# A change to a kernel

A Trainium2 kernel in Tile. Each change is traced through the code before it is run; then its result is given, and at the end why.

## The inputs

From the reference program:

~~~python
D_MODEL = 1024
BATCH = 1
SEQ = 1024
DEPTH = 1
N_MIXERS = 2
N_HYENA_LAYERS = (DEPTH + N_MIXERS - 1) // N_MIXERS
N_NA_LAYERS = DEPTH // N_MIXERS
GRID_W = 64
RMS_EPS = 1e-6
HY_SHORT_CONV = 3
HY_EMB_DIM = 33
HY_N_BANDS = (HY_EMB_DIM - 1) // 2
HY_FILTER_WIDTH = 64
HY_FAST_DECAY_PCT = 0.3
HY_SLOW_DECAY_PCT = 1.5
HY_DECAY_TARGET = 1e-2
NA_HEADS = 16
NA_HEAD_DIM = D_MODEL // NA_HEADS
NA_KH = 8
NA_KW = 16
FFN_HIDDEN = -(-8 * D_MODEL // (3 * 256)) * 256
kernel_name = "hybrid_hyena_natten_encoder"
_drawn_inputs = setup_inputs
def setup_inputs(seed: int = 0) -> dict:
    key = jax.random.key(seed)
    ks = iter(jax.random.split(key, 40))
    nrm = lambda shape, scale: scale * jax.random.normal(next(ks), shape, jnp.float32)
    D, F, NH, NN = D_MODEL, FFN_HIDDEN, N_HYENA_LAYERS, N_NA_LAYERS
    base_decay = jnp.abs(jnp.linspace(math.log(HY_DECAY_TARGET) / HY_SLOW_DECAY_PCT,
                                      math.log(HY_DECAY_TARGET) / HY_FAST_DECAY_PCT, D, dtype=jnp.float32))
    return {
        "x": nrm((BATCH, SEQ, D), 1.0),
        "norm_mix": 1.0 + nrm((DEPTH, D), 0.02),
        "norm_ffn": 1.0 + nrm((DEPTH, D), 0.02),
        "norm_final": 1.0 + nrm((D,), 0.02),
        "hy_w_in": nrm((NH, D, 3 * D), D ** -0.5),
        "hy_b_in": nrm((NH, 3 * D), 0.02),
        "hy_conv_w": nrm((NH, HY_SHORT_CONV, 3 * D), HY_SHORT_CONV ** -0.5),
        "hy_conv_b": nrm((NH, 3 * D), 0.02),
        "hy_f_w1": nrm((NH, HY_EMB_DIM, HY_FILTER_WIDTH), HY_EMB_DIM ** -0.5),
        "hy_f_b1": nrm((NH, HY_FILTER_WIDTH), 0.02),
        "hy_f_w2": nrm((NH, HY_FILTER_WIDTH, HY_FILTER_WIDTH), HY_FILTER_WIDTH ** -0.5),
        "hy_f_b2": nrm((NH, HY_FILTER_WIDTH), 0.02),
        "hy_f_w3": nrm((NH, HY_FILTER_WIDTH, HY_FILTER_WIDTH), HY_FILTER_WIDTH ** -0.5),
        "hy_f_b3": nrm((NH, HY_FILTER_WIDTH), 0.02),
        "hy_f_freq": 1.0 + nrm((NH, HY_FILTER_WIDTH), 0.02),
        "hy_f_wout": nrm((NH, HY_FILTER_WIDTH, 2 * D), HY_FILTER_WIDTH ** -0.5),
        "hy_decay": base_decay * (1.0 + nrm((NH, 2, D), 0.05)),
        "hy_skip": nrm((NH, D), 0.5),
        "hy_w_out": nrm((NH, D, D), D ** -0.5),
        "hy_b_out": nrm((NH, D), 0.02),
        "na_w_qkv": nrm((NN, D, 3 * D), D ** -0.5),
        "na_b_qkv": nrm((NN, 3 * D), 0.02),
        "na_rpb": nrm((NN, NA_HEADS, 2 * NA_KH - 1, 2 * NA_KW - 1), 0.02),
        "na_w_o": nrm((NN, D, D), D ** -0.5),
        "na_b_o": nrm((NN, D), 0.02),
        "ffn_w_gate": nrm((DEPTH, D, F), D ** -0.5),
        "ffn_w_up": nrm((DEPTH, D, F), D ** -0.5),
        "ffn_w_down": nrm((DEPTH, F, D), F ** -0.5),
    }
def setup_inputs(seed=0):
    import zlib
    import numpy as np
    out = dict(_drawn_inputs(seed))
    spreads = {}
    factors = {'norm_mix': 3.148,
     'norm_ffn': 12.898,
     'norm_final': 8.961,
     'hy_b_in': 3.52,
     'hy_conv_b': 3.364,
     'hy_f_b1': 8.0,
     'hy_f_b2': 8.0,
     'hy_f_b3': 8.0,
     'hy_f_freq': 8.0,
     'hy_decay': 3.354,
     'hy_b_out': 22.552}
    for name, (base, spread) in spreads.items():
        noise = np.random.default_rng([zlib.crc32(name.encode()), seed]).standard_normal(out[name].shape)
        drawn = base * np.exp(spread * noise) if base else spread * noise
        out[name] = __import__('jax').numpy.asarray(drawn.astype(out[name].dtype))
    for name, factor in factors.items():
        out[name] = (out[name] * factor).astype(out[name].dtype)
    return out
~~~

## The kernel

This version passes the check below. Parts that the changes do not touch are left out, as marked.

~~~python
from contextlib import ExitStack
import numpy as np
import concourse.bass as bass
import concourse.tile as tile
from concourse import mybir
from concourse.masks import make_identity
from concourse._compat import with_exitstack
F32 = mybir.dt.float32
F32R = mybir.dt.float32r
AF = mybir.ActivationFunctionType
ALU = mybir.AluOpType
AX = mybir.AxisListType
D = 1024
L = 1024
F = 2816
P = 128
NB = 8
TCKW = dict(schedule_with_timeline_sim=True)
POS = (0, 1, 3, 6, 4, 5, 7, 2)
KAPPA = float(np.sqrt(0.5))
EPS = 1e-6
MAGIC = 12582912.0
INV2PI = float(np.float32(1.0 / (2.0 * np.pi)))
PI_IN = float(np.nextafter(np.float32(np.pi), np.float32(0)))
def constants():
    m = np.arange(P)
    j = np.arange(NB)
    k = np.arange(P)
    n = NB * m[:, None] + j[None, :]
    num = (2 * k + 1)[None, None, :] * n[:, :, None]
    ang = np.pi * (num % 4096) / 2048.0
    c, s = np.cos(ang), np.sin(ang)
    fwd = np.stack([c, -s, s], axis=1).astype(np.float32)
    ct = np.transpose(c, (2, 1, 0)) / 1024.0
    st = np.transpose(s, (2, 1, 0)) / 1024.0
    inv = np.stack([ct, -st], axis=1).astype(np.float32)
    f32 = np.float32
    t = (np.arange(L, dtype=f32) / f32(L - 1)).astype(f32)
    w = (f32(2.0 * np.pi) * np.arange(L, dtype=f32) / f32(L)).astype(f32)
    b0, b1 = f32(1e-4), f32(15.0)
    step = (np.arange(16, dtype=f32) / f32(15)).astype(f32)
    bands = (b0 * (f32(1.0) - step) + b1 * step).astype(f32)
    bands[-1] = b1
    bw = (bands[None, :] * w[:, None]).astype(f32).astype(np.float64)
    feat = np.concatenate([t[:, None], np.cos(bw), -np.sin(bw)], axis=1).astype(f32)
    order = (NB * m[None, :] + j[:, None]).reshape(-1)
    fp = feat[order].T
    feat2 = np.concatenate([fp[:, :512], fp[:, 512:]], axis=0)
    negt = -t[n]
    return {
        "fwd": np.ascontiguousarray(fwd),
        "inv": np.ascontiguousarray(inv),
        "feat": np.ascontiguousarray(feat2),
        "negt": np.ascontiguousarray(negt),
    }
def packed(inputs, const):
    def diag2(w):
        n, c = w.shape
        o = np.zeros((2 * n, 2 * c), np.float32)
        o[:n, :c] = w
        o[n:, c:] = w
        return o
    def columns(v, n):
        return np.asarray(v).reshape(n, P).T
    i = {k: np.asarray(v)[0] for k, v in inputs.items() if k.startswith("hy_")}
    both = np.zeros((P, 2, P), np.float32)
    for h in range(2):
        for o in range(2):
            for n in range(64):
                both[h * 64 + n, h, o * 64 + n] = 1.0
    vec = [np.tile(np.asarray(inputs[k]).reshape(64), 2)[:, None] for k in
           ("hy_f_freq", "hy_f_b1", "hy_f_b2", "hy_f_b3")]
    return {
        "layer1": np.concatenate([const["feat"], diag2(i["hy_f_w1"])], axis=1),
        "layers": np.concatenate([diag2(i["hy_f_w2"]), diag2(i["hy_f_w3"])], axis=1),
        "both": both.reshape(P, 2 * P),
        "columns": np.concatenate(
            vec
            + [
                columns(i["hy_skip"], NB),
                columns(i["hy_b_in"], 24),
                columns(i["hy_conv_w"], 72),
                columns(i["hy_conv_b"], 24),
                const["negt"],
            ],
            axis=1,
        ),
    }
@with_exitstack
def hyena_ffn_kernel(ctx: ExitStack, tc: tile.TileContext, a: dict, out: bass.AP):
    nc = tc.nc
    V, S, G, T = nc.vector, nc.scalar, nc.gpsimd, nc.tensor
    xv = a["x"][0].rearrange("(m j) d -> m j d", j=NB)
    ov = out[0].rearrange("(m j) d -> m j d", j=NB)
    TERMS = ((0, 0), (0, 1), (1, 0))
    sb = ctx.enter_context(tc.tile_pool(name="sb", bufs=1))
    ps = ctx.enter_context(tc.tile_pool(name="ps", bufs=2, space=bass.MemoryType.PSUM))
    def mm_psum(name):
        return ps.tile([P, 1024], F32, tag="mm", name=name)
    def cv_psum(name):
        return ps.tile([P, 1024], F32, tag="cv", name=name)
    def slot(tag, name, shape=(1024,), dt=F32):
        return sb.tile([P, *shape], dt, tag=tag, name=name)
    def small(name, *shape, tag=None, bufs=1, dt=F32):
        return sb.tile([P, *shape], dt, tag=tag or name, name=name, bufs=bufs)
    def load(dst, src):
        return nc.sync.dma_start(dst, src).ins
    def split(hi, lo, src, eng=None):
        S.copy(hi, src)
        (eng or V).tensor_tensor(lo, src, hi.bitcast(F32), ALU.subtract)
    u2 = [
        [slot(f"u{part}{th}", f"u{part}{th}", (NB, 512), F32R) for th in range(2)]
        for part in "hl"
    ]
    def gemm(pt, w, k, first, last, halves=(0, 1)):
        for ti, (wi, ui) in enumerate(TERMS):
            for h in halves:
                T.matmul(
                    pt[:, h * 512 : (h + 1) * 512],
                    w[wi],
                    u2[ui][h][:, k, :],
                    start=first and ti == 0,
                    stop=last and ti == len(TERMS) - 1,
                )
    def low_dma(hi, lo, src):
        S.activation(lo, hi.bitcast(F32), AF.Copy, scale=-1.0)
        G.dma_start(lo.bitcast(F32), src, accum_op=ALU.add)
    def split_dma(hi, lo, src):
        S.copy(hi, src)
        low_dma(hi, lo, src)
    def split_y(i, src, eng=None):
        for th in range(2):
            split(u2[0][th][:, i, :], u2[1][th][:, i, :], src[:, th * 512 : (th + 1) * 512], eng)
    ident = small("ident", P)
    make_identity(nc, ident)
    ones = small("ones", 1)
    V.memset(ones, 1.0)
    epst = small("epst", 1)
    V.memset(epst, EPS)
    warm = small("warm", 1)
    S.sqrt(warm, ones)
    def rstd_of(ss, n, nm):
        w = small(nm, 3 * n, tag=f"rs{n}", bufs=2)
        rt, r0, q = (w[:, i * n : (i + 1) * n] for i in range(3))
        S.activation(rt, ss, AF.Sqrt, bias=epst)
        V.reciprocal(r0, rt)
        V.scalar_tensor_tensor(q, ss, EPS, r0, ALU.add, ALU.mult)
        V.scalar_tensor_tensor(q, q, -0.5, r0, ALU.mult, ALU.mult)
        V.scalar_tensor_tensor(r0, q, 1.5, r0, ALU.add, ALU.mult)
        return r0
    w_raw, w_hl = {}, {}
    w_count = [0]
    def w_load(n, tag="wt"):
        wt = slot(tag, f"wt{n}", (NB, P))
        load(wt, a["hy_w_in"][0][:, n * P : (n + 1) * P].rearrange("(k p) c -> p k c", p=P))
        w_raw[n] = wt
    def w_high(n):
        whl = slot(f"whl{w_count[0] % 2}", f"whl{n}", (2, NB, P), F32R)
        w_count[0] += 1
        S.copy(whl[:, 0], w_raw[n])
        w_hl[n] = whl[:, 0], whl[:, 1]
    def w_low(n):
        low_dma(*w_hl[n], w_raw.pop(n))
    def w_split(n):
        w_high(n)
        w_low(n)
    z_psum = {}
    def project(n, ks, halves=(0, 1)):
        if n not in z_psum:
            z_psum[n] = mm_psum(f"z{n}")
        for k in ks:
            gemm(z_psum[n], [x[:, k, :] for x in w_hl[n]], k, k == 0, k == NB - 1, halves)
    cp = small("cp", 140)
    cols2, cols, negt = cp[:, 0:12], cp[:, 12:132], cp[:, 132:140]
    beta = small("beta", 24)
    edge = small("edge", 24, 2)
    sums = small("sums", NB)
    fwd01 = slot("fwd01", "fwd01", (2, NB, P))
    fwd = [fwd01[:, 0], fwd01[:, 1], slot("fwd2", "fwd2", (NB, P))]
    mc = slot("ct_g", "mc")
    feat, w1 = mc[0:66, 0:512], mc[0:66, 512:640]
    w2, w3 = mc[:, 640:768], mc[:, 768:896]
    both = slot("ct_d", "both", (2, P))
    ark = slot("ab_d", "ark", (2, 1024))
    hnn = slot("ab_g", "hnn", (2, 1024))
    gmix = slot("x0", "gmix")
    xs = []
    for jp in range(4):
        xt = slot(("gg0", "gg1", "ss", "cr")[jp], f"xt{jp}", (2, 1024))
        xs += [xt[:, 0], xt[:, 1]]
    hyena = ExitStack()
    hyena.enter_context(
        tc.manual_schedule(
            engines={
                mybir.EngineType.PE,
                mybir.EngineType.DVE,
                mybir.EngineType.Activation,
                mybir.EngineType.Pool,
                mybir.EngineType.SP,
            }
        )
    )
    rows = slot("inv", "rows", (2, 1024))
    S.dma_start(rows[0:1, 0], a["norm_mix"])
    V.memset(rows[0:1, 1, 0:P], 1.0)
    load(xs[0], xv[:, 0, :])
    load(xs[1], xv[:, 1, :])
    load(cp, a["columns"])
    load(mc[0:66, 0:640], a["layer1"])
    load(xs[2], xv[:, 2, :])
    load(mc[:, 640:896], a["layers"])
    load(xs[3], xv[:, 3, :])
    w_load(16)
    load(xs[4], xv[:, 4, :])
    load(xs[5], xv[:, 5, :])
    w_load(8, "hs")
    load(xs[6], xv[:, 6, :])
    load(xs[7], xv[:, 7, :])
    def broadcast_gain():
        pt = cv_psum("gain")
        for h in range(2):
            c = slice(h * 512, (h + 1) * 512)
            T.matmul(pt[:, c], rows[0:1, 1, 0:P], rows[0:1, 0, c], start=True, stop=True)
        V.tensor_scalar(gmix, pt, 1.0, None, ALU.mult)
    xns, tps = {}, {}
    def square(j):
        S.activation(
            slot("sT", f"jk{j}"), xs[j], AF.Square, scale=1.0 / 32.0, accum_out=sums[:, j : j + 1]
        )
    rs = {}
    def rstd(j, n=1):
        r = rstd_of(sums[:, j : j + n], n, f"ra{j}")
        for q in range(n):
            rs[j + q] = r[:, q : q + 1]
    def scaled(j):
        xn = xns[j] = slot(("s0", "s1", "xz", "vz")[j % 4], f"xn{j}")
        V.scalar_tensor_tensor(xn, xs[j], rs[j], gmix, ALU.mult, ALU.mult)
    def turn_in(j):
        pt = (mm_psum if j in (0, 2) else cv_psum)(f"tp{j}")
        for k in range(NB):
            T.transpose(pt[:, k * P : (k + 1) * P], xns[j][:, k * P : (k + 1) * P], ident)
        tps[j] = pt.rearrange("p (k m) -> p k m", k=NB)
    def u_of(part, j):
        return u2[part][j // 4][:, :, j % 4 * P : (j % 4 + 1) * P]
    def u_high(j):
        S.copy(u_of(0, j), tps[j])
    def u_low(j):
        V.tensor_tensor(u_of(1, j), tps[j], u_of(0, j).bitcast(F32), ALU.subtract)
    def conv_params():
        bi, cw = cols[:, 0:24], [cols[:, 24 + 24 * i : 48 + 24 * i] for i in range(3)]
        V.tensor_tensor(beta, cw[0], cw[1], ALU.add)
        V.tensor_tensor(beta, beta, cw[2], ALU.add)
        V.tensor_tensor(beta, beta, bi, ALU.mult)
        V.tensor_tensor(beta, beta, cols[:, 96:120], ALU.add)
        V.scalar_tensor_tensor(edge[:, :, 0], cw[0], -1.0, bi, ALU.mult, ALU.mult)
        V.scalar_tensor_tensor(edge[:, :, 1], cw[2], -1.0, bi, ALU.mult, ALU.mult)
    mlp_psum = {}
    def half(t, li):
        return t[:, li // 2, li % 2 * 512 : (li % 2 + 1) * 512]
    def mlp_mm(li):
        pm = mlp_psum[li] = cv_psum(f"pmlp{li}")
        T.matmul(
            pm[:, 0:512],
            (w1, w2, w3)[li],
            feat if li == 0 else half(hnn, li - 1),
            start=True,
            stop=True,
        )
    turn = small("turn", 1)
    def mlp_turns(li):
        ar = half(ark, li)
        V.tensor_scalar(ar, mlp_psum[li][:, 0:512], cols2[:, li + 1 : li + 2], turn, ALU.add, ALU.mult)
    def mlp_sin(li):
        ar, kq = half(ark, li), half(ark, 3)
        V.tensor_scalar(kq, ar, MAGIC, None, ALU.add)
        V.scalar_tensor_tensor(ar, kq, MAGIC, ar, ALU.subtract, ALU.subtract)
        S.activation(half(hnn, li), ar, AF.Sin, scale=-2.0 * PI_IN)
    def both_mm():
        pm = mlp_psum[3] = cv_psum("pboth")
        for h in range(2):
            T.matmul(pm[:, h * 512 : (h + 1) * 512], both[:, h], half(hnn, 2), start=True, stop=True)
    def hs_parts():
        for h in range(2):
            c = slice(h * 512, (h + 1) * 512)
            pm = mlp_psum[3][:, c]
            S.copy(hs[:, c], pm)
            V.tensor_tensor(hs[64:128, c], pm[64:128], hs[64:128, c].bitcast(F32), ALU.subtract)
    def piece(n, lo, hi, ti):
        if n not in z_psum:
            z_psum[n] = mm_psum(f"z{n}")
        wi, ui = TERMS[ti]
        for k in range(NB):
            T.matmul(
                z_psum[n][:, lo:hi],
                w_hl[n][wi][:, k, :],
                u2[ui][lo // 512][:, k, lo % 512 : (hi - 1) % 512 + 1],
                start=k == 0 and ti == 0 and lo % 512 == 0,
                stop=k == NB - 1,
                skip_group_check=ti > 0 or lo % 512 > 0,
            )
    yd = ctx.enter_context(tc.tile_pool(name="yd", bufs=1, space=bass.MemoryType.DRAM))
    xb = yd.tile([P, NB, 1024], F32, tag="xb", name="xb")
    ydram = [yd.tile([P, 1024], F32, tag=f"yd{i}", name=f"yd{i}") for i in range(NB - 2)]
    def weights_of(n):
        return (cols[:, 24 + 24 * i + n : 25 + 24 * i + n] for i in range(3))
    def conv_base(z, n):
        _, w1_, _ = weights_of(n)
        S.activation(z, z_psum[n], AF.Identity, bias=beta[:, n : n + 1], scale=w1_)
    def conv_rest(z, n):
        w0, _, w2_ = weights_of(n)
        pt = z_psum.pop(n)
        for o, i, w in (
            (z[:, 128:1024], pt[:, 0:896], w0),
            (z[:, 0:896], pt[:, 128:1024], w2_),
            (z[:, 1:128], pt[:, 896:1023], w0),
            (z[:, 896:1023], pt[:, 1:128], w2_),
        ):
            V.scalar_tensor_tensor(o, i, w, o, ALU.mult, ALU.add)
        V.tensor_tensor(z[:, 0:1024:1023], z[:, 0:1024:1023], edge[:, n, :], ALU.add)
    tap_bufs = []
    n_tap = [0]
    def tap_buf():
        if not tap_bufs:
            two = slot("gg0", "taps", (2, 1024))
            tap_bufs.extend([two[:, 0], two[:, 1], slot("ct_g", "tap2")])
        n_tap[0] += 1
        return tap_bufs[(n_tap[0] - 1) % 3]
    second = {}
    def conv_dma(z, n, between=None):
        w0, _, w2_ = weights_of(n)
        pt = z_psum.pop(n)
        ta, tb = tap_buf(), tap_buf()
        S.activation(ta[:, 128:1024], pt[:, 0:896], AF.Copy, scale=w0)
        S.activation(ta[:, 1:128], pt[:, 896:1023], AF.Copy, scale=w0)
        S.copy(ta[:, 0:1], edge[:, n, 0:1])
        G.dma_start(z, ta, accum_op=ALU.add)
        if between:
            between()
        S.activation(tb[:, 0:896], pt[:, 128:1024], AF.Copy, scale=w2_)
        S.activation(tb[:, 896:1023], pt[:, 1:128], AF.Copy, scale=w2_)
        S.copy(tb[:, 1023:1024], edge[:, n, 1:2])
        second[n] = z, tb
    def second_tap(n):
        z, tb = second.pop(n)
        G.dma_start(z, tb, accum_op=ALU.add)
    def ab_tiles(tag, nm):
        ab = slot(tag, nm + "ab", (2, 2, 4, P))
        return ab[:, 0], ab[:, 1]
    def butterfly(av, bv, o, nm, packed=False):
        a23 = av[:, :, 3:1:-1] if packed else av[:, :, 2:4]
        b3 = 2 if packed else 3
        b2 = 3 if packed else 2
        om, op_ = (ALU.add, ALU.subtract) if packed else (ALU.subtract, ALU.add)
        of = o.rearrange("p r q c -> p (r q) c")
        af = av.rearrange("p r q c -> p (r q) c")
        bf = bv.rearrange("p r q c -> p (r q) c")
        ct = slot("ct_d", nm + "ct", (8, P))
        cc = ct[:, 0:4].rearrange("p (r q) c -> p r q c", r=2)
# ... lines 359 to 379 left out
        for q, kap in ((1, KAPPA), (5, -KAPPA)):
            V.scalar_tensor_tensor(
                o[:, :, q : q + 2], bv[:, :, 0:2], kap, av[:, :, 0:2], ALU.mult, ALU.add
            )
    def run(steps, n=None):
        for x in steps:
            if x == n:
                return
    def first_level(pt, av, bv, r):
        ar, br = (t[:, r].rearrange("p j c -> p (j c)") for t in (av, bv))
        S.copy(br, pt[:, 512:1024])
        V.tensor_tensor(ar, pt[:, 0:512], br, ALU.add)
        V.tensor_tensor(br, pt[:, 0:512], br, ALU.subtract)
    F_, Z_ = {}, {}
    class Filter:
        def __init__(f, i):
            f.i = i
            c = slice(i * P, (i + 1) * P)
            f.fw = small(f"fw{i}", 2, P, tag="fw")
            f.dc = small(f"dc{i}", 2, P, tag="dc", bufs=2)
            src = a["hy_f_wout"][0].rearrange("k (h d) -> k h d", h=2)[:, :, c]
            load(f.fw[0:64], src)
            load(f.fw[64:128], src)
            load(f.dc, a["hy_decay"][0][:, c].partition_broadcast(P))
            F_[i] = f
        def ready(f):
            i = f.i
            f.fwh = small(f"fwh{i}", 2, P, tag="fwh", bufs=2, dt=F32R)
            f.fwl = small(f"fwl{i}", 2, P, tag="fwl", bufs=2, dt=F32R)
            S.copy(f.fwh, f.fw)
            S.activation(f.dc, f.dc, AF.Abs)
            f.hw = slot("hw", f"hw{i}", (NB, 2, P))
        def window(f, j):
            S.activation(f.hw[:, j], f.dc, AF.Exp, scale=negt[:, j : j + 1])
        def low(f):
            V.tensor_tensor(f.fwl, f.fw, f.fwh.bitcast(F32), ALU.subtract)
        def windows(f):
            f.ready()
            f.low()
            for j in range(NB):
                f.window(j)
        def taps_mm(f):
            f.ph = []
            for hf in range(2):
                pt = cv_psum(f"ph{f.i}_{hf}")
                for jj in range(4):
                    j = 4 * hf + jj
                    o = pt[:, jj * 256 : (jj + 1) * 256]
                    js = slice(j * P, (j + 1) * P)
                    T.matmul(o, hs[:, js], f.fwh, start=True, stop=False)
                    T.matmul(o, hs[:, js], f.fwl, start=False, stop=True)
                f.ph.append(pt)
        def taps(f):
            for hf in range(2):
                hv = f.hw[:, 4 * hf : 4 * hf + 4].rearrange("p j h c -> p (j h c)")
                V.tensor_tensor(hv, f.ph[hf], hv, ALU.mult)
            V.memset(f.hw[0:1, 0, 1, :], 0.0)
        def spectrum_mm(f):
            f.pg = []
            for r in range(2):
                pt = cv_psum(f"pg{f.i}_{r}")
                for j in range(NB):
                    jj = (NB - j) % NB
                    o = pt[:, j * P : (j + 1) * P]
                    T.matmul(o, fwd[r][:, j, :], f.hw[:, j, 0, :], start=True, stop=False)
                    T.matmul(o, fwd[2 * r][:, jj, :], f.hw[:, jj, 1, :], start=False, stop=True)
                f.pg.append(pt)
        def first(f, r):
            if r == 0:
                f.av, f.bv = ab_tiles("ab_g", f"g{f.i}")
            first_level(f.pg[r], f.av, f.bv, r)
        def butterfly(f):
            f.gg = slot("gg1", f"gg{f.i}", (2, NB, P))
            return butterfly(f.av, f.bv, f.gg, f"g{f.i}")
        def absolute(f):
            f.hv = f.hw.rearrange("p j h c -> p (j h c)")
            S.activation(f.hv, f.hv, AF.Abs)
        def norm(f):
            f.l1 = l1s[:, f.i % 2]
            for n in (1024, 512, 256):
                V.tensor_tensor(f.hv[:, 0:n], f.hv[:, 0:n], f.hv[:, n : 2 * n], ALU.add)
            V.tensor_tensor(f.l1, f.hv[:, 0:128], f.hv[:, 128:256], ALU.add)
    class Block:
        pass
    blocks = [Block() for _ in range(NB)]
    l1s = slot("junk", "l1s", (4, P))
    def x1_base(b):
        z = blocks[b]
        z.xz = slot("xz", f"xz{b}")
        conv_base(z.xz, 8 + b)
    def x1_rest(b):
        conv_rest(blocks[b].xz, 8 + b)
    def v_conv(b, between=None):
        z = blocks[b]
        z.vz = slot("vz", f"vz{b}")
        conv_base(z.vz, 16 + b)
        conv_dma(z.vz, 16 + b, between)
    def x0_conv(b, last=False):
        z = blocks[b]
        z.x0 = slot("vz" if last else "x0", f"x0{b}")
        conv_base(z.x0, b)
        if last:
            conv_rest(z.x0, b)
        else:
            conv_dma(z.x0, b)
    def signal(b):
        z = blocks[b]
        z.s = slot(f"s{b % 2}", f"sig{b}")
        V.tensor_tensor(z.s, z.vz, z.xz, ALU.mult)
    def turn_signal(b):
        z = blocks[b]
        z.pst = cv_psum(f"pst{b}")
        for j in range(NB):
            T.transpose(z.pst[:, j * P : (j + 1) * P], z.s[:, j * P : (j + 1) * P], ident)
    def turned_signal(b):
        z = blocks[b]
        z.sT = slot("sT", f"sT{b}", (NB, P))
        S.copy(z.sT.rearrange("p j c -> p (j c)"), z.pst)
    def forward_mm(b):
        z = blocks[b]
        z.pp = []
        for r in range(2):
            pt = cv_psum(f"pp{b}_{r}")
            for j in range(NB):
                T.matmul(
                    pt[:, j * P : (j + 1) * P], fwd[r][:, j, :], z.sT[:, j, :], start=True, stop=True
                )
            z.pp.append(pt)
    def forward_first(b, r):
        z = blocks[b]
        if r == 0:
            z.av, z.bv = ab_tiles("ab_d", f"s{b}")
        first_level(z.pp[r], z.av, z.bv, r)
    def forward_rest(b):
        z = blocks[b]
        z.ss = slot("ss", f"ss{b}", (2, NB, P))
        return butterfly(z.av, z.bv, z.ss, f"s{b}")
    def pointwise(b):
        z, gg = blocks[b], F_[b].gg
        z.cr = slot("cr", f"cr{b}", (2, NB, P))
        V.tensor_tensor(z.cr, z.ss[:, 0:1].broadcast_to([P, 2, NB, P]), gg[:, ::-1], ALU.mult)
        V.tensor_tensor(z.ss[:, 0], z.ss[:, 1], gg[:, 0], ALU.mult)
        V.scalar_tensor_tensor(z.ss[:, 1], z.ss[:, 1], -1.0, gg[:, 1], ALU.mult, ALU.mult)
        V.tensor_tensor(z.cr, z.cr, z.ss, ALU.add)
    def inverse(b):
        z = blocks[b]
        av, bv = ab_tiles("ab_d", f"y{b}")
        V.tensor_tensor(av, z.cr[:, :, 0:4], z.cr[:, :, 4:8], ALU.add)
        V.tensor_tensor(bv, z.cr[:, :, 0:4], z.cr[:, :, 4:8], ALU.subtract)
        z.vv = slot("cr", f"vv{b}", (2, NB, P))
        run(butterfly(av, bv, z.vv, f"y{b}", packed=True))
    def inverse_mm(b):
        z = blocks[b]
        z.pn = cv_psum(f"pn{b}")
        T.matmul(z.pn[:, 0:1], F_[b].l1, ones, start=True, stop=True)
        z.py = cv_psum(f"py{b}")
        for j in range(NB):
            o = z.py[:, j * P : (j + 1) * P]
            T.matmul(o, z.vv[:, 1, POS[j], :], inv[:, 0, j, :], start=True, stop=False)
            T.matmul(o, z.vv[:, 0, POS[j], :], inv[:, 1, j, :], start=False, stop=True)
    def skip_scale(b):
        s = blocks[b].s
        S.activation(s, s, AF.Copy, scale=cols2[:, 4 + b : 5 + b])
    def scale_of(b):
        z = blocks[b]
        z.rn = small(f"rn{b}", 1, tag="rn", bufs=2)
        V.reciprocal(z.rn, z.pn[:, 0:1])
    def finish(b):
        z = blocks[b]
        if not hasattr(z, "rn"):
            scale_of(b)
        V.scalar_tensor_tensor(z.s, z.py, z.rn, z.s, ALU.mult, ALU.add)
    def gate(b):
        z = blocks[b]
        V.tensor_tensor(z.s, z.s, z.x0, ALU.mult)
        if b < NB - 2:
            load(ydram[b], z.s)
        else:
            split_y(b, z.s)
    def x_plus_bias(j):
        load(xb[:, j], xv[:, j, :])
    def add_bias(j):
        G.dma_start(xb[:, j], a["hy_b_out"].partition_broadcast(P)[:, 0, :], accum_op=ALU.add)
    def first_half(n, ti):
        piece(n, 0, 512, ti)
    def second_half(n, ti):
        if n not in z_psum:
            z_psum[n] = mm_psum(f"z{n}")
        wi, ui = TERMS[ti]
        for k in range(NB):
            T.matmul(
                z_psum[n][:, 512:1024],
                w_hl[n][wi][:, k, :],
                u2[ui][1][:, k, :],
                start=k == 0 and ti == 0,
                stop=k == NB - 1 and ti == len(TERMS) - 1,
            )
    Filter(0)
    load(both, a["both"])
    broadcast_gain()
    square(0)
    rstd(0)
    scaled(0)
    square(1)
    rstd(1)
    turn_in(0)
    mlp_mm(0)
    scaled(1)
    V.tensor_scalar(turn, cols2[:, 0:1], INV2PI, None, ALU.mult)
    mlp_turns(0)
    square(2)
    square(3)
    rstd(2, 2)
    u_high(0)
    turn_in(1)
    scaled(2)
    w_high(16)
    u_low(0)
    u_high(1)
    turn_in(2)
    scaled(3)
    u_low(1)
    square(4)
    square(5)
    u_high(2)
    rstd(4, 2)
    turn_in(3)
    scaled(4)
    u_high(3)
    u_low(2)
    first_half(16, 0)
    square(6)
    turn_in(4)
    w_high(8)
    square(7)
    u_low(3)
    scaled(5)
    rstd(6, 2)
    w_low(16)
    first_half(8, 0)
    u_high(4)
    turn_in(5)
    first_half(16, 1)
    scaled(6)
    u_low(4)
    u_high(5)
    w_low(8)
    w_load(17)
    for i in range(3):
        load(fwd[i], a["fwd"][:, i])
    inv = slot("inv", "inv", (2, NB, P))
    load(inv, a["inv"])
    first_half(8, 1)
    turn_in(6)
    scaled(7)
    u_high(6)
    u_low(5)
    turn_in(7)
    first_half(16, 2)
    u_high(7)
    u_low(6)
    mlp_sin(0)
    u_low(7)
    mlp_mm(1)
    first_half(8, 2)
    second_half(16, 0)
    mlp_turns(1)
    mlp_sin(1)
    second_half(16, 1)
    mlp_mm(2)
    second_half(16, 2)
    conv_params()
    mlp_turns(2)
    mlp_sin(2)
    F_[0].ready()
    F_[0].low()
    second_half(8, 0)
    hs = slot("hs", "hs", dt=F32R)
    both_mm()
    hs_parts()
    for j in range(NB):
        F_[0].window(j)
    w_split(17)
    w_load(0)
    second_half(8, 1)
    second_half(8, 2)
    v_conv(0)
    second_tap(16)
    def period(b):
        nxt = b + 1 < NB
        f = F_[b]
        f.taps_mm()
        x1_base(b)
        f.taps()
        early, late = (17 + b, b) if nxt else (b, None)
        project(early, (0, 1))
        if b > 0:
            second_tap(b - 1)
        x1_rest(b)
        signal(b)
        f.spectrum_mm()
        f.first(0)
        if nxt:
            w_split(b)
            w_load(9 + b)
        turn_signal(b)
        f.first(1)
        turned_signal(b)
        project(early, (2,))
        f.absolute()
        steps = f.butterfly()
        run(steps, 4)
        forward_mm(b)
        forward_first(b, 0)
        forward_first(b, 1)
        project(early, range(3, NB))
        run(steps)
        f.norm()
        if b > 0:
            skip_scale(b - 1)
            inverse_mm(b - 1)
        if nxt:
            w_split(9 + b)
            if 1 <= b <= 4:
                x_plus_bias(2 * b - 2)
                x_plus_bias(2 * b - 1)
            Filter(b + 1)
            v_conv(b + 1)
            project(b, range(NB))
        run(forward_rest(b))
        if b > 0:
            finish(b - 1)
        if nxt:
            n2 = 18 + b if b + 2 < NB else b + 1
            w_load(n2)
            F_[b + 1].windows()
            second_tap(17 + b)
        pointwise(b)
        if b > 0:
            gate(b - 1)
        inverse(b)
        if nxt:
            w_split(n2)
            if 1 <= b <= 4:
                add_bias(2 * b - 2)
                add_bias(2 * b - 1)
            if b + 2 < NB:
                w_load(b + 1)
            x0_conv(b)
            project(9 + b, range(NB))
    for b in range(NB - 1):
        period(b)
    wo = a["hy_w_out"][0].rearrange("(k p) d -> p k d", p=P)
    wo_slots = (("whl0", "gg0", "fwd01", "ab_g"), ("hw", "gg1", "ss", "ab_d"))
    wos = [[None] * 4, [None] * 4]
    wo_raw = {}
    def wo_load(h, q, tag):
        raw = wo_raw[h, q] = slot(tag, f"wo{h}{q}", (2, 512))
        load(raw, wo[:, 2 * q : 2 * q + 2, h * 512 : (h + 1) * 512])
    def wo_split(h, q):
        hl = slot(wo_slots[h][q], f"wohl{h}{q}", (2, 2, 512), F32R)
        split_dma(hl[:, 0], hl[:, 1], wo_raw.pop((h, q)))
        wos[h][q] = hl[:, 0], hl[:, 1]
    yrs = {}
    def y_load(k, t):
        yrs[k] = t
        load(t, ydram[k])
    def y_high(k):
        for th in range(2):
            S.copy(u2[0][th][:, k, :], yrs[k][:, th * 512 : (th + 1) * 512])
    def y_low(k):
        for th in range(2):
            low_dma(u2[0][th][:, k, :], u2[1][th][:, k, :], yrs[k][:, th * 512 : (th + 1) * 512])
    def out_mm(o, h, j, k, terms=range(len(TERMS))):
        th, m = divmod(j, 4)
        for ti in terms:
            yi, wi = TERMS[ti]
            T.matmul(
                o,
                u2[yi][th][:, k, m * P : (m + 1) * P],
                wos[h][k // 2][wi][:, k % 2, :],
                start=(k == 0 and ti == 0),
                stop=(k == NB - 1 and ti == len(TERMS) - 1),
            )
    PAIRS = [(j, j + 4) for j in range(4)]
    po = []
    def out_part(m, ks, terms=range(len(TERMS))):
        for k in ks:
            for q, j in enumerate(PAIRS[m]):
                out_mm(po[m][:, q * 512 : (q + 1) * 512], 0, j, k, terms)
    x1_tags = ("x0", "s0", "xz", "sT", "ct_g", "ct_d", "s1", "vz")
    x1 = {}
    def x1_load(j):
        x1[j] = slot(x1_tags[j], f"x1{j}")
        load(x1[j], xb[:, j])
    b, f = NB - 1, F_[NB - 1]
    f.taps_mm()
    x1_base(b)
    f.taps()
    project(b, (0, 1))
    second_tap(b - 1)
    wo_load(0, 0, "wt")
    wo_split(0, 0)
    y_load(0, slot("hs", "yr0"))
    x1_rest(b)
    signal(b)
    wo_load(0, 1, "xz")
    wo_load(0, 2, "wt")
    y_load(1, slot("ct_g", "yr1"))
    f.spectrum_mm()
    f.first(0)
    turn_signal(b)
    f.first(1)
    turned_signal(b)
    project(b, (2,))
    steps = f.butterfly()
    run(steps, 4)
    wo_split(0, 1)
    forward_mm(b)
    forward_first(b, 0)
    forward_first(b, 1)
    project(b, range(3, NB))
    run(steps)
    y_load(2, slot("fwd2", "yr2"))
    y_load(3, slot("sT", "yr3"))
    wo_split(0, 2)
    f.absolute()
    skip_scale(b - 1)
    f.norm()
    inverse_mm(b - 1)
    scale_of(b - 1)
    x0_conv(b, True)
    wo_load(0, 3, "xz")
    yr45 = slot("whl1", "yr45", (2, 1024))
    y_load(4, yr45[:, 0])
    y_load(5, yr45[:, 1])
    wo_load(1, 0, "wt")
    po += [mm_psum("po00"), mm_psum("po01"), cv_psum("po02")]
    for k in range(6):
        y_high(k)
        y_low(k)
        for m in range(3):
            out_part(m, (k,), (0, 1))
    wo_split(0, 3)
    run(forward_rest(b))
    pointwise(b)
    for k in range(6):
        for m in range(3):
            out_part(m, (k,), (2,))
    finish(b - 1)
    gate(b - 1)
    wo_split(1, 0)
    x1_load(4)
    gffn = slot("fwd2", "gffn")
    load(gffn, a["norm_ffn"].partition_broadcast(P)[:, 0, :])
    x1_load(2)
    x1_load(3)
    wo_load(1, 1, "whl1")
    x1_load(0)
    x1_load(1)
    inverse(b)
    skip_scale(b)
    wo_load(1, 2, "wt")
    wo_split(1, 1)
    x1_load(5)
    wo_load(1, 3, "whl1")
    for m in range(3):
        out_part(m, (6,))
    inverse_mm(b)
    finish(b)
    gate(b)
    wo_split(1, 2)
    x1_load(7)
    x1_load(6)
    po.append(cv_psum("po03"))
    out_part(3, range(7))
    wo_split(1, 3)
    NF = F // P
    NP = NF // 2
    HD = [yd.tile([P, NP, 512], F32, tag=f"hd{i}", name=f"hd{i}") for i in range(7)]
    X1D = [yd.tile([P, 1024], F32, tag=f"xd{j}", name=f"xd{j}") for j in range(NB)]
    wg, wu, wd = a["ffn_w_gate"][0], a["ffn_w_up"][0], a["ffn_w_down"][0]
    def store(dst, src):
        G.dma_start(dst, src)
    sq2a = small("sq2", NB, 2)
    sq2 = [sq2a[:, j] for j in range(NB)]
    def x1_half(j, h, o):
        c = slice(h * 512, (h + 1) * 512)
        V.tensor_tensor(x1[j][:, c], x1[j][:, c], o, ALU.add)
        S.activation(
            slot("junk", f"jq{j}{h}", (512,)), x1[j][:, c], AF.Square, accum_out=sq2[j][:, h : h + 1]
        )
        load(X1D[j][:, c], x1[j][:, c])
# ... lines 873 to 879 left out
    def t_op(nm, hi_tag, lo_tags):
        hi = slot(hi_tag, f"{nm}h", (4, 512), F32R)
        if len(lo_tags) == 1:
            lo = [slot(lo_tags[0], f"{nm}l", (4, 512), F32R)]
        else:
            lo = [slot(t, f"{nm}l{i}", (2, 512), F32R) for i, t in enumerate(lo_tags)]
        tops[nm] = (hi, lo)
    def normed(j):
        w = small(f"rq{j}", 4, tag="rs1", bufs=2)
        sc, rt, r0, q = (w[:, i : i + 1] for i in range(4))
        V.scalar_tensor_tensor(sc, sq2[j][:, 1:2], 1.0 / D, sq2[j][:, 0:1], ALU.mult, ALU.add)
        S.sqrt(rt, sc)
        V.reciprocal(r0, rt)
        V.scalar_tensor_tensor(q, sc, -0.5, r0, ALU.mult, ALU.mult)
        V.tensor_tensor(q, q, r0, ALU.mult)
        V.scalar_tensor_tensor(r0, q, 1.5, r0, ALU.add, ALU.mult)
        for h in range(2):
            d = x1[j][:, h * 512 : (h + 1) * 512]
            V.scalar_tensor_tensor(d, d, r0, gffn[:, h * 512 : (h + 1) * 512], ALU.mult, ALU.mult)
    def turned(j):
        pt = cv_psum(f"tp{j}")
        for k in range(NB):
            T.transpose(pt[:, k * P : (k + 1) * P], x1[j][:, k * P : (k + 1) * P], ident)
        return pt.rearrange("p (k m) -> p k m", k=NB)
    def cols_of(m):
        return slice(m * P, (m + 1) * P)
    def top_left(m, pt):
        ms = cols_of(m)
        S.copy(u2[0][0][:, :, ms], pt)
        S.copy(x1[m].rearrange("p (k m) -> p k m", k=NB), pt)
        return lambda: V.tensor_tensor(
            u2[1][0][:, :, ms], pt, u2[0][0][:, :, ms].bitcast(F32), ALU.subtract
        )
# ... lines 913 to 922 left out
        def part(nm, src, eng):
            hi, lo = tops[nm]
            S.copy(hi[:, :, ms], src)
            n = 4 // len(lo)
            for x, l in enumerate(lo):
                ks = slice(x * n, (x + 1) * n)
                eng.tensor_tensor(l[:, :, ms], src[:, ks], hi[:, ks, ms].bitcast(F32), ALU.subtract)
# ... lines 930 to 941 left out
    def b_op(nm):
        if nm in tops:
            hi, lo = tops[nm]
            n = 4 // len(lo)
            return lambda k: (hi[:, k, :], lo[k // n][:, k % n, :])
        th, k0 = {"B11": (0, 0), "B21": (0, 4), "B22": (1, 4), "T4": (1, 0)}[nm]
        return lambda k: (u2[0][th][:, k0 + k, :], u2[1][th][:, k0 + k, :])
    OPS = ("fwd2", "vz", "s1", "xz", "sT")
    RAW = ("x0", "ct_g", "s0", "ct_d")
    n_op, n_raw, n_unit = [0], [0], [0]
    def w_op(nm, src):
        t = slot(OPS[n_op[0] % len(OPS)], nm, (2, 4, P), F32R)
        n_op[0] += 1
        split(t[:, 0], t[:, 1], src)
        return t
    class Unit:
# ... lines 958 to 972 left out
        def begin(u, early=False):
            n = n_unit[0] % 2
            n_unit[0] += 1
            u.s_tag = ("ab_d", "ss")[n]
            if not early:
                u.sum_tiles()
            u.uu = slot(("gg1", "hw")[n], f"{u.nm}u", (3, 512))
            ab, u.dc = mm_psum(f"{u.nm}ab"), cv_psum(f"{u.nm}dc")
            u.pa, u.pb, u.pd, u.pc = ab[:, 0:512], ab[:, 512:1024], u.dc[:, 0:512], u.dc[:, 512:1024]
        def sum_tiles(u):
            u.s = slot(u.s_tag, f"{u.nm}s", (4, 4, P))
        def product(u, pt, x, src, bn, first, t=None):
            t = w_op(f"{u.nm}{x}", src) if t is None else t
            b = b_op(bn)
            for k in range(4):
                for ti, (wi, ui) in enumerate(TERMS):
# ... lines 989 to 995 left out
                    )
        def p1(u, t=None):
            u.product(u.pa, "a", u.a11, "B11", True, t)
        def p1_out(u):
            S.copy(u.uu[:, 0], u.pa)
        def p2(u, t=None):
            u.product(u.pa, "b", u.a12, "B21", False, t)
        def sums(u, eng):
            eng.tensor_tensor(u.s[:, 0], u.a21, u.a22, ALU.add)
            eng.tensor_tensor(u.s[:, 1], u.s[:, 0], u.a11, ALU.subtract)
        def sum3(u):
            V.tensor_tensor(u.s[:, 2], u.a11, u.a21, ALU.subtract)
        def sum4(u):
            V.tensor_tensor(u.s[:, 3], u.a12, u.s[:, 1], ALU.subtract)
        def middle(u, early=False):
            t = u.early if early else {}
            u.product(u.pb, "f", u.s[:, 1], "T2", True, t.get("f"))
            V.tensor_tensor(u.uu[:, 1], u.uu[:, 0], u.pb, ALU.add)
            if not early:
                u.sum3()
            u.product(u.pc, "g", u.s[:, 2], "T3", True, t.get("g"))
            V.tensor_tensor(u.uu[:, 2], u.uu[:, 1], u.pc, ALU.add)
            u.product(u.pd, "e", u.s[:, 0], "T1", True, t.get("e"))
        def end(u, out, early=False):
            if not early:
                u.sum4()
            V.tensor_tensor(out[:, 2], u.uu[:, 2], u.pd, ALU.add)
            u.product(u.pc, "d", u.a22, "T4", False)
            u.product(u.pd, "c", u.s[:, 3], "B22", False)
            u2b = u.uu[:, 1:2].broadcast_to([P, 2, 512])
            V.tensor_tensor(out[:, 0:2], u2b, u.dc.rearrange("p (q c) -> p q c", q=2), ALU.add)
    seq = (0, 4, 1, 5, 2, 3, 6, 7)
    turns, late = {}, []
    def turn(j):
        turns[j] = turned(j)
    def post(j):
        late.append(top_left(j, turns[j]) if j < 4 else top_sums(j % 4, turns[j]))
    def post_late():
        while late:
            late.pop(0)()
    def early_op(t, src):
        split_dma(t[:, 0], t[:, 1], src)
        return t
    with tc.manual_schedule(
        engines={mybir.EngineType.PE, mybir.EngineType.DVE, mybir.EngineType.Activation}
    ):
        pts = {}
        for n, j in enumerate(seq):
# ... lines 1044 to 1049 left out
            if n == 1:
                t_op("T1", "ab_g", ("gg0",))
                t_op("T2", "cr", ("fwd01",))
                t_op("T3", "whl1", ("hs", "wt"))
            if 1 <= n <= 6:
# ... lines 1055 to 1103 left out
    held = []
    def pair(i, ug=None, uu_=None):
        put = store if i < NP - 1 else lambda *x: held.append(x)
        g = slot("inv", f"g{i}", (4, 512))
        early = ug is not None
        if not early:
            ug = Unit(i, wg, "wg")
# ... lines 1111 to 1152 left out
    for t, n in (
        ("cr", 1), ("fwd01", 1), ("whl1", 1), ("ab_g", 1), ("gg0", 1), ("uh0", 2), ("ul0", 2), ("uh1", 2),
    ):
        tl = slot(t, f"wd{len(wds)}", (n, 4, 512))
        wds += [tl[:, q] for q in range(n)]
    B11, B12, B21, B22 = range(4)
    def load_quad(x, i):
        f, d = divmod(x, 2)
        load(wds[i][:, x], wd[i * 256 + f * P : i * 256 + (f + 1) * P, d * 512 : (d + 1) * 512])
    y1t = slot("ul1", "y1t", (4, 1024))
    y1 = [y1t[:, j] for j in range(4)]
    def load_y1(r, c):
        for q in range(4):
            j, cs = 4 * r + q, slice(c * 512, (c + 1) * 512)
            load(y1[j][:, cs], X1D[j][:, cs])
# ... lines 1168 to 1177 left out
    SETS = (
# ... lines 1179 to 1183 left out
    HRAW = ("hs", "wt", "sT", "fwd2")
    n_b = [0]
    BATCH = [(i, min(2, NP - i)) for i in range(0, NP, 2)]
    def hi_lo(tags, nm):
        if len(tags) == 1:
            t = slot(tags[0], nm, (2, 2, 512), F32R)
            return t[:, 0], t[:, 1]
        return tuple(slot(t, nm + t, (2, 512), F32R) for t in tags)
    def operands(nm, hx, wsrc, i, n):
        b = n_b[0]
        n_b[0] += 1
        c = (0, 3, 1, 0, 3, 1)[b] if b < 6 else (b - 1) % 3
        hr = slot(HRAW[b % len(HRAW)], f"hr{nm}{i}", (2, 512))
        store(hr[:, 0:n], HD[hx][:, i : i + n, :])
        ho = hi_lo(SETS[c][0], f"ho{nm}{i}")
        split(ho[0][:, 0:n], ho[1][:, 0:n], hr[:, 0:n])
        wo_ = hi_lo(SETS[c][1], f"wo{nm}{i}")
        for q in range(n):
            split(wo_[0][:, q], wo_[1][:, q], wsrc(i + q))
        return ho, wo_
    def mms(pt, ho, wo_, q, n, fresh, first, last):
        for x in range(n):
            for ti, (hi_, wi) in enumerate(TERMS):
                T.matmul(
                    pt,
                    ho[hi_][:, x, q * P : (q + 1) * P],
                    wo_[wi][:, x, :],
                    start=fresh and first and x == 0 and ti == 0,
                    stop=last and x == n - 1 and ti == len(TERMS) - 1,
                    skip_group_check=not fresh,
                )
    def product2(nm, banks, hx, wsrc, fresh, done, held=0):
        late = len(BATCH) - held
        for bi, (i, n) in enumerate(BATCH[:late]):
            ho, wo_ = operands(nm, hx, wsrc, i, n)
            for q in range(4):
                mms(banks[q], ho, wo_, q, n, fresh, bi == 0, bi == len(BATCH) - 1)
        rest = [(operands(nm, hx, wsrc, i, n), n) for i, n in BATCH[late:]]
        for q in range(4):
            for x, ((ho, wo_), n) in enumerate(rest):
                mms(banks[q], ho, wo_, q, n, fresh, False, x == len(rest) - 1)
            done(q)
    def four(fn, nm):
        ts = [fn(f"{nm}{x}") for x in range(2)]
        return [ts[q // 2][:, q % 2 * 512 : (q % 2 + 1) * 512] for q in range(4)]
    def add(dst, x, y):
        V.tensor_tensor(dst, x, y, ALU.add)
    def into(banks, r, c, then=None):
        def done(q):
            d = y1[4 * r + q][:, c * 512 : (c + 1) * 512]
            add(d, d, banks[q])
            if then:
                then(q)
        return done
    def wq(x):
        return lambda i: wds[i][:, x]
    def less(dst, x, y):
        def src(i):
            w = wds[i]
            V.tensor_tensor(w[:, dst], w[:, x], w[:, y], ALU.subtract)
            return w[:, dst]
        return src
    sqs = small("sqs", 8)
    def square(j, c, e):
        S.activation(
            slot("junk", f"jf{j}{c}", (512,)), y1[j][:, c * 512 : (c + 1) * 512], AF.Square, accum_out=e
        )
    def right(j):
        e, d = sqs[:, j : j + 1], y1[j][:, 512:1024]
        square(j, 1, e)
        V.tensor_scalar(e, e, 1.0 / D, EPS, ALU.mult, ALU.add)
        V.tensor_tensor(d, d, gfin[:, 512:1024], ALU.mult)
# ... lines 1256 to 1277 left out
    load_y1(0, 1)
    gfin = slot("vz", "gfin")
    load(gfin, a["norm_final"].partition_broadcast(P))
    for i in range(NP):
        load_quad(B21, i)
    load_y1(1, 0)
    by = four(cv_psum, "by")
# ... lines 1285 to 1288 left out
    by = four(cv_psum, "bz")
    product2("p2", by, 1, wq(B21), True, into(by, 0, 0, scale))
    product2("p4", bx, 3, less(B21, B21, B12), False, into(bx, 1, 0, lambda q: scale(4 + q)), 3)
_INS = [
# ... lines 1293 to 1295 left out
def kernel(**inputs):
# ... lines 1297 to 1304 left out
    for name, arr in data.items():
        key = f"in_{name}_dram"
        arrays[key] = arr
        args[name] = nc.dram_tensor(
            key, arr.shape, mybir.dt.from_np(arr.dtype), kind="ExternalInput"
        ).ap()
    out = nc.dram_tensor("out_0_dram", (1, L, D), F32, kind="ExternalOutput").ap()
# ... lines 1312 to 1316 left out
~~~

## The check

Each version is built for the chip and then run in the instruction-level simulator with its race detector on. The run must end, and the outputs must be finite and agree with the reference within bounds. A version can fail by a data race, a semaphore race, a deadlock, NaN or inf, wrong values, a read of memory that it has not written, or a refusal by the build. The simulator fills memory that was never written with NaN and refuses most reads of bytes that still belong to an earlier tile. Tile gives a tile its slot at its first write; tiles of one tag take their slots in the order in which the code first writes them, while other ready work may be reordered; a deadlock over slots is found when the kernel is built.

## Change 1, to the kernel above

~~~diff
--- before.py
+++ after.py
@@ -640,31 +640,34 @@
     u_low(6)
     mlp_sin(0)
     u_low(7)
+    second_half(16, 0)
     mlp_mm(1)
     first_half(8, 2)
-    second_half(16, 0)
+    F_[0].ready()
+    w_high(17)
     mlp_turns(1)
     mlp_sin(1)
     second_half(16, 1)
     mlp_mm(2)
     second_half(16, 2)
     conv_params()
+    w_low(17)
+    w_load(0)
+    F_[0].low()
+    z0 = blocks[0]
+    z0.vz = slot("vz", "vz0")
+    conv_base(z0.vz, 16)
     mlp_turns(2)
     mlp_sin(2)
-    F_[0].ready()
-    F_[0].low()
     second_half(8, 0)
     hs = slot("hs", "hs", dt=F32R)
     both_mm()
     hs_parts()
+    conv_rest(z0.vz, 16)
     for j in range(NB):
         F_[0].window(j)
-    w_split(17)
-    w_load(0)
     second_half(8, 1)
     second_half(8, 2)
-    v_conv(0)
-    second_tap(16)
     def period(b):
         nxt = b + 1 < NB
         f = F_[b]
~~~

### Trace

1. The hunk, line by line.
- `second_half(16, 0)` moves above `mlp_mm(1)`: PE, columns 512:1024 of `z16` (tag `mm`).
- `F_[0].ready()` moves up: ACT, tags `fwh`, `dc`.
- `w_high(17)` is new before `mlp_turns(1)`: ACT, tag `whl{w_count % 2}`. `w_low(17)` and `w_load(0)` follow `conv_params()`: ACT and Pool DMA for the first, SP DMA and tag `wt` for the second.
- `F_[0].low()` moves up: DVE, tag `fwl`.
- `z0.vz` takes tag `vz`; `conv_base` (ACT) stands before `mlp_turns(2)`, `conv_rest` (DVE) after `hs_parts()`.
- `w_split(17)`, `w_load(0)`, `v_conv(0)` and `second_tap(16)` are removed from the end.

2. Does early `second_half(16, 0)` read ready data? It reads `w_hl[16][0]` and `u2[0][1]`, k = 0..7. `u2[0][1]` holds j = 4..7, last written by `u_high(7)`, which stands earlier. Its `start` at k = 0 falls in the upper bank, columns 512:1024 (2 KiB of fp32), so `first_half(16, *)` in the lower bank keeps its bits. In order.

3. Which slot does `w_high(17)` take? `w_count` is 0 at `w_high(16)`, giving `whl0`; 1 at `w_high(8)`, giving `whl1`; 2 at `w_high(17)`, giving `whl0` again. Tag `whl0` lives in pool `sb` with `bufs=1`. So the tile `whl17` wants the single slot that `whl16` holds, and its first write is `S.copy(whl[:, 0], w_raw[n])`.

4. Is `whl16` finished by then? Its readers on the PE are `w_hl[16][wi]` in `first_half(16, 0..2)` and `second_half(16, 0..2)`. With `TERMS` = (0,0), (0,1), (1,0), `second_half(16, 1)` reads the high half and `second_half(16, 2)` the low half. Both stand after `w_high(17)` in the code. The slot is freed only after every accessor of the old tile, so the copy must wait for the PE to finish `second_half(16, 2)`. Overwriting early is thus excluded; what remains is whether the wait can be met.

5. Can the PE reach `second_half(16, 2)` while ACT stands at that copy? `tc.manual_schedule` was entered with PE, DVE, Activation, Pool and SP, so these engines take the code order. PE from here: `second_half(16, 0)`, `mlp_mm(1)`, `first_half(8, 2)`, `second_half(16, 1)`, `mlp_mm(2)`, `second_half(16, 2)`.
- `mlp_mm(1)` reads `half(hnn, 0)`, written by `mlp_sin(0)`, earlier on ACT: met.
- `first_half(8, 2)` reads `whl8`'s low half from `w_low(8)`, earlier: met.
- `second_half(16, 1)` reads `u2[1][1]`, complete with `u_low(7)`: met.
- `mlp_mm(2)` reads `half(hnn, li - 1)` = `half(hnn, 1)`. Its writer is `S.activation(half(hnn, li), ar, AF.Sin, ...)` in `mlp_sin(1)`.

ACT's order is `mlp_sin(0)`, the `ready()` pair, `w_high(17)`, then `mlp_sin(1)`. The sine stands behind the blocked copy, and the Trainium skill states that ScalarE's queue is strict FIFO. The ring closes: copy of `whl17` → release of `whl16` → `second_half(16, 2)` → `mlp_mm(2)` → `mlp_sin(1)` → copy of `whl17`.

6. Could another buffer break the ring? The `whl` tag has one buffer, and the two-way alternation is through the name only; `whl1` is `whl8`, still read by `second_half(8, *)`. Before the change, `w_split(17)` came after `second_half(16, 2)`, hence no ring there. The ring has no alternative edge.

7. Remaining places. `w_load(0)` takes `wt` after `w_low(17)` pops the raw tile: ordered. `vz0` follows `xn7` in `vz`, last read by `turn_in(7)`: ordered. `conv_base(z0.vz, 16)` reads `z16` after `second_half(16, 2)`, and `beta` after `conv_params()`: written. `conv_rest` supplies the `w0` and `w2` taps and `edge` on DVE, so `second_tap(16)` has no remaining duty, and `second` simply has no key 16; `period(0)` calls `second_tap(17)`, whose key `v_conv(1)` writes. The tap counter starts two lower, harmless to the rotation over three buffers.

8. `F_[0].ready()` uses `f.fw` and `f.dc`, loaded by `Filter(0)`; `low()` follows `ready()`, so `fwh` is written. Nothing fails there.

9. Weighing: every other move has its producer before its reader. The `whl0` ring is certain under the fixed engine order and independent of timing, and a slot cycle is found at the build. A deadlock is expected there, before any run.

Verdict before the run: it deadlocks (chance of passing: 3 in 100).

### Result

The version deadlocked.

~~~text
DeadlockException: Deadlock detected!
Tile wt0_401 (needed by I-402, InstDMACopy from kernel.py::107) is waiting for a slot of tag 'wt' of pool 'sb' (bufs=1); all of that tag's slots are held by wt17_295.
Tile whl17_369 (needed by I-370, InstTensorCopy from kernel.py::160) is waiting for a slot of tag 'whl0' of pool 'sb' (bufs=1); all of that tag's slots are held by whl16_187.
If the tiles on a line above must be live at the same time, raise bufs= for their tag or give some of them another tag.
  line 1315, in kernel: with tile.TileContext(nc, **TCKW) as tc:
~~~

## Trying a fix

Step 5 found it: whl17_369, wanted by I-370, is the `w_high(17)` copy, and whl16_187 its holder; wt0_401 merely follows, since wt17_295 awaits `w_low(17)`. The copy must stand behind `mlp_sin(1)`; placing it after `second_half(16, 2)` also keeps `whl16`'s readers ahead.

~~~diff
--- before.py
+++ after.py
@@ -645,5 +645,4 @@
     first_half(8, 2)
     F_[0].ready()
-    w_high(17)
     mlp_turns(1)
     mlp_sin(1)
@@ -651,4 +650,5 @@
     mlp_mm(2)
     second_half(16, 2)
+    w_high(17)
     conv_params()
     w_low(17)
~~~

ACT now issues `mlp_sin(1)` before the copy, so `mlp_mm(2)` and `second_half(16, 2)` can finish and free `whl16`; `w_low(17)` then frees `wt17` for `wt0`. No tile is added. The remaining risk is a fault the deadlock hid, in the first convolution moved to DVE or the Pool DMAs' new order. `conv_rest` covers both taps and the edges and frees `z16` before `project(17, (0, 1))`, so a pass is likely. Chance of passing: 88 in 100.

The patched version passed the check.

The run confirms that the ring is gone and that the rest of the change passes; the patched version was not run on a chip. The patch cures the fault for the check, giving up only the copy's place before `mlp_turns(1)`. The cause's "must stand behind `mlp_sin(1)`" holds only while the copy takes `whl0` and `mlp_mm(2)` stands ahead of `second_half(16, 2)` on the PE: `w_high` could instead take a tag whose slot is already free, or `second_half(16, 2)` could go ahead of `mlp_mm(2)`.

## Why change 1 failed

The deciding rule is that a tile takes its slot at its first write, once the holder is released: the check's text gives the first half, the message the second. `tc.manual_schedule` in the code fixes the order that closes the ring. Before the change `w_split(17)` stood after `second_half(16, 2)`, so the last reader of `whl16` never depended on work behind the copy.

On a chip. The build stops while the instructions are being ordered, so no program exists and nothing reaches a chip.

On a chip. The build stops while the instructions are being ordered, so no program exists and nothing reaches a chip.

The trace in hindsight. The forecast of a deadlock was right. Steps 3 to 5 decided it and hold: the slot, its remaining readers, and the ring through both engines. Step 7's order of `w_load(0)` after `w_low(17)` holds too, but the step did not note that this load would be stuck behind the ring. The moves cleared in steps 2, 7 and 8 also stand in the patched version, which passed. No deciding step rested on left-out lines.

To carry over. When a tile's first write is moved earlier under a fixed engine order, find which tile holds its slot, from the counter where the tag's name rotates, then check that no access to that holder stands behind the new first write on the same engine or waits, directly or through other engines, on work placed behind it.
